# A change to a kernel

A Trainium2 kernel in Tile. Each change is traced through the code before it is run; then its result is given, and at the end why.

## The inputs

From the reference program:

~~~python
D_MODEL = 1024
BATCH = 1
SEQ = 1024
DEPTH = 1
DEC_BATCH = 1
DEC_SEQ = 32
PAST_LEN = 128
CHUNK = 64
N_PAST_CHUNKS = 8
ATT_HEADS = 8
ATT_HEAD_DIM = 64
ATT_WIDTH = ATT_HEADS * ATT_HEAD_DIM
MAX_REL = 256
REL_SIZE = MAX_REL + CHUNK
M_HEADS = 4
M_HEAD_DIM = 128
M_WIDTH = M_HEADS * M_HEAD_DIM
CONV_W = 4
D_FF = -(-8 * D_MODEL // (3 * 256)) * 256
IN_WIDTH = 3 * ATT_WIDTH + 4 * M_WIDTH + 2 * M_HEADS + 2 * D_MODEL
EPS = 1e-6
NEG = -1e30
kernel_name = 'hybrid_stream_bandattn_mlstm_step'
_drawn_inputs = setup_inputs
def setup_inputs(seed: int = 0) -> dict:
    key = jax.random.key(seed)
    ks = jax.random.split(key, 32)
    f32 = jnp.float32
    D = D_MODEL
    def nrm(k, shape, scale):
        return jax.random.normal(k, shape, f32) * scale
    pc = min(N_PAST_CHUNKS * CHUNK, PAST_LEN)
    b_if = jnp.concatenate([
        nrm(ks[14], (DEPTH, M_HEADS), 0.1),
        jnp.linspace(3.0, 6.0, M_HEADS, dtype=f32)[None, :] + nrm(ks[15], (DEPTH, M_HEADS), 0.1),
    ], axis=-1)
    return {
        'x_prompt': nrm(ks[0], (BATCH, SEQ, D), 1.0),
        'x_sample': nrm(ks[1], (DEC_BATCH, DEC_SEQ, D), 1.0),
        'cache_k': nrm(ks[2], (DEPTH, DEC_BATCH, pc, ATT_HEADS, ATT_HEAD_DIM), 1.0),
        'cache_v': nrm(ks[3], (DEPTH, DEC_BATCH, pc, ATT_HEADS, ATT_HEAD_DIM), 1.0),
        'state_conv': nrm(ks[4], (DEPTH, DEC_BATCH, CONV_W - 1, 2 * M_WIDTH), 1.0),
        'state_C': nrm(ks[5], (DEPTH, DEC_BATCH, M_HEADS, M_HEAD_DIM, M_HEAD_DIM), 1.0),
        'state_n': nrm(ks[6], (DEPTH, DEC_BATCH, M_HEADS, M_HEAD_DIM), 1.0),
        'state_m': nrm(ks[7], (DEPTH, DEC_BATCH, M_HEADS), 1.0),
        'c_prompt': nrm(ks[8], (BATCH, D), 1.0),
        'c_sample': nrm(ks[9], (DEC_BATCH, D), 1.0),
        'w_ada': nrm(ks[10], (DEPTH, D, 6 * D), 0.5 * D ** -0.5),
        'b_ada': nrm(ks[11], (DEPTH, 6 * D), 0.02),
        'g_mix': 1.0 + nrm(ks[12], (DEPTH, D), 0.02),
        'w_in': nrm(ks[13], (DEPTH, D, IN_WIDTH), D ** -0.5),
        'b_if': b_if,
        'conv_w': nrm(ks[16], (DEPTH, CONV_W, 2 * M_WIDTH), CONV_W ** -0.5),
        'conv_b': nrm(ks[17], (DEPTH, 2 * M_WIDTH), 0.02),
        'rel_bias': nrm(ks[18], (DEPTH, ATT_HEADS, REL_SIZE), 0.5),
        'mh_gain': 1.0 + nrm(ks[19], (DEPTH, M_WIDTH), 0.02),
        'w_br_att': nrm(ks[20], (DEPTH, ATT_WIDTH, D), ATT_WIDTH ** -0.5),
        'w_br_mlstm': nrm(ks[21], (DEPTH, M_WIDTH, D), M_WIDTH ** -0.5),
        'w_out': nrm(ks[22], (DEPTH, D, D), D ** -0.5),
        'g_ffn': 1.0 + nrm(ks[23], (DEPTH, D), 0.02),
        'w_gate_up': nrm(ks[24], (DEPTH, D, 2 * D_FF), D ** -0.5),
        'w_down': nrm(ks[25], (DEPTH, D_FF, D), D_FF ** -0.5),
        'g_final': 1.0 + nrm(ks[26], (D,), 0.02),
    }
def setup_inputs(seed=0):
    import zlib
    import numpy as np
    out = dict(_drawn_inputs(seed))
    spreads = {}
    factors = {'cache_k': 3.1, 'rel_bias': 4.908, 'mh_gain': 28.668, 'g_ffn': 8.0, 'g_final': 7.47}
    for name, (base, spread) in spreads.items():
        noise = np.random.default_rng([zlib.crc32(name.encode()), seed]).standard_normal(out[name].shape)
        drawn = base * np.exp(spread * noise) if base else spread * noise
        out[name] = jnp.asarray(drawn.astype(out[name].dtype))
    for name, factor in factors.items():
        out[name] = (out[name] * factor).astype(out[name].dtype)
    return out
~~~

## The kernel

This version passes the check below. Parts that the changes do not touch are left out, as marked.

~~~python
from contextlib import ExitStack
import concourse.bass as bass
import concourse.tile as tile
from concourse import mybir
from concourse.masks import make_identity
from concourse._compat import with_exitstack
F32 = mybir.dt.float32
F32R = mybir.dt.float32r
BF16 = mybir.dt.bfloat16
AF = mybir.ActivationFunctionType
ALU = mybir.AluOpType
ENG = mybir.EngineType
PSUM = bass.MemoryType.PSUM
DRAM = bass.MemoryType.DRAM
P = 128
D = 1024
S = 1024
TS = 32
T = S + TS
NT = 352
TILES = [(0, NT), (NT, 2 * NT), (2 * NT, 3 * NT)]
KD = D // P
H = 8
DH = 64
MH = 4
DFF = 2816
NF = DFF // P
EPS = 1e-6
BIG = 1e30
WIN = 640
FLEN = 767
NB = 9
NC = NB * MH
QA, KA, VA, QM, KM, VM, OM, GT, GA, GM = 0, 512, 1024, 1536, 2048, 2560, 3072, 3584, 3592, 4616
R_ADA, R_GMIX, R_GFFN, R_GAIN, R_CW, R_CB, R_C = 0, 48, 56, 64, 68, 100, 108
PASSES = ((0, 0), (1, 0), (0, 1))
def col_segments(lo, hi):
    out = []
    if lo < S:
        out.append((0, lo, min(hi, S)))
    if hi > S:
        out.append((1, max(lo, S), hi))
    return out
class Weights:
    def __init__(self):
        self.blocks = []
        self.loaded = self.split_n = self.done = 0
    def add(self, block):
        self.blocks.append(block)
    def advance(self):
        blocks = self.blocks
        n = len(blocks)
        while self.done < n and blocks[self.done][2] == 0:
            self.done += 1
        while True:
            if self.split_n < min(n, self.done + 2) and self.split_n < self.loaded:
                x = blocks[self.split_n]
                x[3] = x[1](x[3])
                self.split_n += 1
            elif self.loaded < min(n, self.split_n + 3):
                x = blocks[self.loaded]
                x[3] = x[0]()
                self.loaded += 1
            else:
                return
    def use(self, w):
        self.advance()
        assert any(w is x for x in self.blocks[self.done:self.split_n])
        return w[3]
    def used(self, w):
        w[2] -= 1
class Side:
    def __init__(self):
        self.jobs = []
        self.later = []
    def start(self, gen, steps, ticks):
        job = [gen, steps / ticks, 0.0]
        self.jobs.append(job)
        return job
    def step(self, job):
        try:
            next(job[0])
            return True
        except StopIteration:
            self.jobs.remove(job)
            return False
    def tick(self):
        for job in list(self.jobs):
            job[2] += job[1]
            while job[2] >= 1.0 and job in self.jobs:
                job[2] -= 1.0
                self.step(job)
    def drain(self, job):
        while job in self.jobs:
            self.step(job)
    def flush(self):
        todo, self.later = self.later, []
        for fn in todo:
            fn()
# ... lines 100 to 109 left out
):
# ... lines 111 to 116 left out
    cp = ctx.enter_context(tc.tile_pool(name="const", bufs=1))
    slots = ctx.enter_context(tc.tile_pool(name="slots", bufs=16))
    wraw = ctx.enter_context(tc.tile_pool(name="wraw", bufs=3))
    wsp = ctx.enter_context(tc.tile_pool(name="wsp", bufs=2))
    tmp = ctx.enter_context(tc.tile_pool(name="tmp", bufs=4))
    dr = ctx.enter_context(tc.tile_pool(name="scratch", bufs=1, space=DRAM))
    mm = ctx.enter_context(tc.tile_pool(name="mm", bufs=3, space=PSUM))
    ps = ctx.enter_context(tc.tile_pool(name="ps", bufs=1, space=PSUM))
# ... lines 125 to 127 left out
    def nm(s):
        uid[0] += 1
        return f"{s}_{uid[0]}"
    def slot(shape, dt=F32):
        return slots.tile(shape, dt, tag="s", name=nm("s"))
    def tmpt(shape=(P, T), dt=F32):
        return tmp.tile(list(shape), dt, tag="t", name=nm("t"))
    def mmt():
        return mm.tile([P, 512], F32, tag="mm", name=nm("mm"))
    def ps_s():
        return ps.tile([P, 1024], F32, tag="S", name=nm("psS"))
    def ps_t():
        return ps.tile([P, 1024], F32, tag="PT", name=nm("psT"))
    def ps_v():
        return ps.tile([P, 512], F32, tag="pv", name=nm("psV"))
    def f(ap):
        return ap.bitcast(F32)
    side = Side()
    W = Weights()
    ident = cp.tile([P, P], F32, name="ident")
    make_identity(nc, ident)
    ones = cp.tile([P, 2], F32, name="ones")
    pool.memset(ones, 1.0)
    mhalf = cp.tile([P, 16], F32, name="mhalf")
# ... lines 152 to 169 left out
    NR = R_C + 16
    cols = cp.tile([P, NR], F32, name="cols")
    csil = cp.tile([P, 2, KD], F32, name="csil")
    csr = cp.tile([P, KD, 4], F32R, name="csr")
    def param_cols():
        pt = ps_v()
        pe.transpose(pt[:, :NR], prow[:NR], ident[:NR, :NR])
        dve.tensor_copy(cols, pt[:, :NR])
        act.activation(csil, cols[:, R_C:R_C + 16].rearrange("p (c k) -> p c k", c=2), AF.Silu)
        csk = csil.rearrange("p c k -> p k c")
        dve.tensor_copy(csr[:, :, 0:2], csk)
        dve.tensor_tensor(csr[:, :, 2:4], csk, f(csr[:, :, 0:2]), op=ALU.subtract)
    def bc2(ap):
        return ap.unsqueeze(1).to_broadcast([P, 2, KD])
    def bcast_cols(dst, col, widths, base):
        at, i = base, 0
        while i < len(widths):
            pt = mmt()
            o, start = 0, at
            while i < len(widths) and o + widths[i] <= 512:
                n = widths[i]
                pe.matmul(pt[:, o:o + n], col[:n, i:i + 1].to_broadcast([n, P]), ident[:n, :n],
# ... lines 192 to 196 left out
    ssq = cp.tile([P, NB], F32, name="ssq")
    pool.memset(ssq, 1.0)
    rstd = cp.tile([P, NB], F32, name="rstd")
    xres = dr.tile([KD, P, T], F32, name="xres")
# ... lines 201 to 205 left out
    def square_sum(i):
        n = P if i < 8 else TS
        src = xtok[i] if i < 8 else xsm
        junk = tmpt((P, D), BF16)
        dve.tensor_tensor_reduce(junk[:n], src, src, 1.0, 0.0, ALU.mult, ALU.add, ssq[:n, i:i + 1])
    def x_transposes(g, j):
        pt = mmt()
        for i in range(4):
            pe.transpose(pt[:, i * P:(i + 1) * P], xtok[g * 4 + i][:, j * P:(j + 1) * P], ident)
        act.activation(xTs[j][:, g * 512:(g + 1) * 512], pt, AF.Copy)
# ... lines 216 to 227 left out
    pool.tensor_scalar(ssq, ssq, 1.0 / D, EPS, op0=ALU.mult, op1=ALU.add)
    pool.tensor_tensor(rstd, ssq, mhalf[:, :NB], op=ALU.pow)
    param_cols()
    RB = tmpt()
# ... lines 232 to 247 left out
    for b in range(2):
        act.activation(arow[:, b * 1024:(b + 1) * 1024], psA[b][:4], AF.Copy)
    pt = ps_v()
    for b in range(16):
        pe.transpose(pt[:, 4 * b:4 * b + 4], arow[:, b * P:(b + 1) * P], ident[:4, :4])
    acol = cp.tile([P, 64], F32, name="acol")
    dve.tensor_copy(acol, pt[:, :64])
    ac3 = acol.rearrange("p (b c) -> p c b", c=4)
    amod = cp.tile([P, 2, 16], F32, name="amod")
    dve.tensor_tensor(amod, ac3[:, 0:2], ac3[:, 2:4], op=ALU.add)
    sh1 = cp.tile([P, 2, KD], F32, name="sh1")
    s1 = cp.tile([P, 2, KD], F32, name="s1")
# ... lines 260 to 264 left out
    def first_h(j):
        h = slot([P, 2, T], F32R)
        hp = tmpt()
        for c, a, b in col_segments(0, T):
            act.activation(h[:, 0, a:b], xTs[j][:, a:b], AF.Identity, bias=sh1[:, c, j:j + 1],
                           scale=s1[:, c, j:j + 1])
            pool.tensor_scalar(hp[:, a:b], xTs[j][:, a:b], s1[:, c, j:j + 1], sh1[:, c, j:j + 1],
                               op0=ALU.mult, op1=ALU.add)
        dve.tensor_tensor(h[:, 1], hp, f(h[:, 0]), op=ALU.subtract)
        hs.append(h)
    def weight(parts, nk, uses=3, cuts=1):
        def load():
            raw = wraw.tile([P, KD, P], F32, tag="wraw", name=nm("wraw"))
            k = 0
            for src in parts:
                n = src.shape[0] // P
                sp.dma_start(raw[:, k:k + n], src.rearrange("(k p) c -> p k c", p=P))
                k += n
            return raw
        def split(raw):
            wt = wsp.tile([P, 2, KD, P], F32R, tag="wsp", name=nm("wsp"))
            for c in range(cuts):
                ks = slice(c * nk // cuts, (c + 1) * nk // cuts)
                act.activation(wt[:, 0, ks], raw[:, ks], AF.Copy)
                eng = pool if cuts > 1 else dve
                eng.tensor_tensor(wt[:, 1, ks], raw[:, ks], f(wt[:, 0, ks]), op=ALU.subtract)
            return wt
        return [load, split, uses, None]
    def unit(w, w0, xt, lo, hi, last=True):
        wt = W.use(w)
        pt = mmt()
        n = len(xt)
        for k in range(n):
            for q, (a, b) in enumerate(PASSES):
                pe.matmul(pt[:, :hi - lo], wt[:, a, w0 + k], xt[k][:, b, lo:hi],
                          start=(k == 0 and q == 0), stop=(k == n - 1 and q == 2))
            if k == n // 2:
                side.flush()
            if k % 2 == 1:
                side.tick()
        if last:
            W.used(w)
        return pt[:, :hi - lo]
    def split_to(dst, src, lo, hi):
        act.activation(dst[:, 0, lo:hi], src, AF.Copy)
        dve.tensor_tensor(dst[:, 1, lo:hi], src, f(dst[:, 0, lo:hi]), op=ALU.subtract)
    gp_cm = tc.tile_pool(name="gates", bufs=1)
    gp = gp_cm.__enter__()
    att_cm = tc.tile_pool(name="att", bufs=2)
    ap_ = att_cm.__enter__()
    ya_d = dr.tile([4, P, T], F32, name="ya_d")
    rb_d = dr.tile([H, P, FLEN], F32, name="rb_d")
    g_d = dr.tile([16, P, T], F32, name="g_d")
    m_d = dr.tile([NC, P], F32, name="m_d")
    def w_cols(c0):
        return weight([w_in[:, c0:c0 + P]], KD)
    plan = []
    att_q, att_k, att_v, vst_t, kf_t, vf_t = {}, {}, {}, {}, {}, {}
    def k_block(hp):
        w = w_cols(KA + hp * P)
        def run():
            kt = att_k[hp] = slot([P, 2, T], F32R)
            kf = ap_.tile([P, T - 512], F32, tag="kf", name=nm("kf"), bufs=1)
            for lo, hi in TILES:
                pt = unit(w, 0, hs, lo, hi)
                split_to(kt, pt, lo, hi)
                a = max(lo, 512)
                if a < hi:
                    act.activation(kf[:, a - 512:hi - 512], pt[:, a - lo:], AF.Copy)
            W.advance()
            side.later.append(lambda: k_tail(hp, kf))
        run.w = w
        return run
    def k_tail(hp, kf):
        pt = mmt()
        for i in range(4):
            pe.transpose(pt[:, i * P:(i + 1) * P], kf[:, i * P:(i + 1) * P], ident)
        put_tokens(pt, new_k_p, hp)
        pt = mmt()
        pe.transpose(pt[:TS, :P], kf[:, 512:], ident)
        stg = ap_.tile([P, 4, P], F32, tag="stg", name=nm("stg"), bufs=2)
        dve.tensor_copy(stg[:TS, 0], pt[:TS, :P])
        sp.dma_start(new_k_s[0, 0].rearrange("t h d -> t (h d)")[:, hp * P:(hp + 1) * P], stg[:TS, 0])
    def put_tokens(pt, out, hp):
        stg = ap_.tile([P, 4, P], F32, tag="stg", name=nm("stg"), bufs=2)
        act.activation(stg, pt.rearrange("p (i c) -> p i c", i=4), AF.Copy)
        sp.dma_start(out[0, 0].rearrange("(i p) h d -> p i (h d)", p=P)[:, :, hp * P:(hp + 1) * P], stg)
    def v_block(hp):
        w = w_cols(VA + hp * P)
        def run():
            vf = tmpt()
            for lo, hi in TILES:
                pt = unit(w, 0, hs, lo, hi)
                act.activation(vf[:, lo:hi], pt, AF.Copy)
            W.advance()
            side.later.append(lambda: v_tail(hp, vf))
        run.w = w
        return run
    def v_tail(hp, vf):
        vt = att_v[hp] = slot([P, 2, KD, P], F32R)
        vst = vst_t[hp] = ap_.tile([TS, 2, P], F32R, tag="vst", name=nm("vst"))
# ... lines 366 to 374 left out
        pt = mmt()
        pe.transpose(pt[:TS, :P], vf[:, S:T], ident)
        stg = ap_.tile([P, 4, P], F32, tag="stg", name=nm("stg"), bufs=2)
# ... lines 378 to 381 left out
    def q_block(hp):
        w = w_cols(QA + hp * P)
        def run():
            qt = att_q[hp] = slot([P, 2, T], F32R)
            for lo, hi in TILES:
                pt = unit(w, 0, hs, lo, hi)
                act.activation(qt[:, 0, lo:hi], pt, AF.Copy, scale=DH ** -0.5)
                dve.scalar_tensor_tensor(qt[:, 1, lo:hi], pt, DH ** -0.5, f(qt[:, 0, lo:hi]),
                                         op0=ALU.mult, op1=ALU.subtract)
        run.w = w
        return run
    def gate_block(g, j):
        w = w_cols((GA, GM)[g] + j * P)
        def run():
            raw = tmpt()
            for lo, hi in TILES:
                pt = unit(w, 0, hs, lo, hi)
                act.activation(raw[:, lo:hi], pt, AF.Copy)
            sp.dma_start(g_d[2 * j + g], raw)
        run.w = w
        return run
    ckv_t = []
    def cache_kv():
# ... lines 405 to 410 left out
        pt = mmt()
# ... lines 412 to 419 left out
    def rel_bias_tile(h):
        bt = ap_.tile([P, WIN], F32, tag="bias", name=nm("bias"))
        base = rb_d[h]
        sp.dma_start(bt, bass.AP(base.tensor, base.offset + 127, [[FLEN - 1, P], [1, WIN]]))
        pool.memset(bt[0:64, 576:640], -BIG)
        pool.memset(bt[64:128, 0:64], -BIG)
        return bt
    def attention(hp):
# ... lines 428 to 432 left out
        def scores(it):
# ... lines 434 to 439 left out
            st = ap_.tile([P, WIN], F32, tag="st", name=nm("st"), bufs=3)
            mx = ap_.tile([P, 4], F32, tag="mx", name=nm("mx"), bufs=4)
            if qi < 8:
                n, q0 = P, qi * P
                k0 = max(0, q0 - 512)
                w = q0 + P - k0
                parts = [(0, 0, w)] if w <= 512 else [(0, 0, w // 2), (512, w // 2, w)]
                for o, a, b in parts:
                    for q, (x, y) in enumerate(PASSES):
                        pe.matmul(sc[:, o:o + b - a], qt[hd, x, q0:q0 + P], kt[hd, y, k0 + a:k0 + b],
                                  start=(q == 0), stop=(q == 2))
                so, bi, sv = st[:, :w], bt[:, WIN - w:], sc[:, :w]
                if len(parts) == 2:
                    so = so.rearrange("p (a b) -> p a b", a=2)
                    bi = bi.rearrange("p (a b) -> p a b", a=2)
                    sv = sc.rearrange("p (a b) -> p a b", a=2)[:, :, :w // 2]
            else:
                n, w = TS, P + TS
                for q, (x, y) in enumerate(PASSES):
# ... lines 459 to 466 left out
        def normalise(st, mx, n, w):
            dve.reciprocal(mx[:n, 3:4], mx[:n, 2:3])
            pool.tensor_scalar(st[:n, :w], st[:n, :w], mx[:n, 3:4], 1.0, op0=ALU.mult, op1=ALU.mult)
        def transposed(st, n, w):
            pT = ps_t()
            pv = ap_.tile([P, 2, WIN], F32R, tag="pT", name=nm("pT"))
            if n == P:
                for b in range(w // P):
                    pe.transpose(pT[:, b * P:(b + 1) * P], st[:, b * P:(b + 1) * P], ident)
                cuts = [(P, 0, w)]
            else:
                pe.transpose(pT[:, :TS], st[:TS, :P], ident[:TS, :TS])
                pe.transpose(pT[:TS, TS:2 * TS], st[:TS, P:w], ident[:TS, :TS])
# ... lines 480 to 483 left out
        def low_part(pT, pv, cuts):
            for m, a, b in cuts:
                dve.tensor_tensor(pv[:m, 1, a:b], pT[:m, a:b], f(pv[:m, 0, a:b]), op=ALU.subtract)
        def values(it, pv, w):
            hh, qi = it
            hd = slice(hh * DH, (hh + 1) * DH)
            if qi % 4 == 0:
                yps[0] = ps_v()
            yp = yps[0]
            if qi < 8:
# ... lines 494 to 500 left out
                if qi % 4 == 3:
                    act.activation(yaT[hd, q0 - 384:q0 + P], yp[:DH], AF.Copy)
            else:
                c0 = (2 * hp + hh) * DH
                for q, (x, y) in enumerate(PASSES):
# ... lines 506 to 509 left out
        items = [(hh, qi) for hh in range(2) for qi in range(9)]
        n = len(items)
        sts, pvs = {}, {}
        for i in range(n + 3):
            if 0 <= i - 2 < n:
                st, mx, m, w = sts.pop(i - 2)
                pT, pv, cuts = transposed(st, m, w)
                pvs[i - 2] = (pv, w)
# ... lines 518 to 523 left out
            if 0 <= i - 3:
                values(items[i - 3], *pvs.pop(i - 3))
            yield
        sp.dma_start(ya_d[hp], yaT)
        if "ya" in dbg:
            sp.dma_start(dbg["ya"][hp], yaT)
    ATT_STEPS = 21
    GT9 = gp.tile([P, NB, 8], F32, name="gates9")
    bif = gp.tile([P, 8], F32, name="bif")
    scol = gp.tile([P, 24], F32, name="scol")
    vms = gp.tile([TS, 2, 2, P + 1], F32, name="vms")
    gw = gp.tile([P, 6, NC], F32, name="gw")
    gt = gp.tile([NC, 7, P], F32, name="gt")
    mrow = gp.tile([1, 4, NC], F32, name="mrow")
    mcol = gp.tile([NC, 2], F32, name="mcol")
    wc = gp.tile([P, 4, NC], F32, name="wc")
    ncv = gp.tile([P, 6, KD], F32, name="ncv")
    tri = gp.tile([P, P], F32, name="tri")
    maskbig = gp.tile([P, P], F32, name="maskbig")
# ... lines 543 to 556 left out
        pt = mmt()
# ... lines 558 to 560 left out
    def vm_block(pr):
        wd = 256 + (8 if pr == 0 else 0)
        def load():
            raw = slot([P, KD, 264])
            sp.dma_start(raw[:, :, :256],
                         w_in[:, VM + pr * 256:VM + (pr + 1) * 256].rearrange("(k p) c -> p k c", p=P))
            if pr == 0:
                sp.dma_start(raw[:, :, 256:264], w_in[:, GT:GT + 8].rearrange("(k p) c -> p k c", p=P))
            return raw
        def split(raw):
            wh, wl = slot([P, KD, 264], F32R), slot([P, KD, 264], F32R)
            act.activation(wh[:, :, :wd], raw[:, :, :wd], AF.Copy)
            dve.tensor_tensor(wl[:, :, :wd], raw[:, :, :wd], f(wh[:, :, :wd]), op=ALU.subtract)
            return wh, wl
        w = [load, split, NB, None]
        def run():
            vp = vm[pr] = slot([P, 8, 2, P + 1])
            pool.memset(vp[:, :, :, P:P + 1], 1.0)
            for i in range(NB):
                whl = W.use(w)
                n = P if i < 8 else TS
                pt = mmt()
                for k in range(KD):
                    for q, (a, b) in enumerate(PASSES):
                        pe.matmul(pt[:n, :wd], hs[k][:, a, i * P:i * P + n], whl[b][:, k, :wd],
                                  start=(k == 0 and q == 0), stop=(k == KD - 1 and q == 2))
                    if k == KD // 2:
                        side.flush()
                    if k % 2 == 1:
                        side.tick()
                W.used(w)
                dst = vp[:, i, :, :P] if i < 8 else vms[:, pr, :, :P]
                act.activation(dst, pt[:n, :256].rearrange("p (h c) -> p h c", h=2), AF.Copy)
                if pr == 0:
                    dve.tensor_tensor(GT9[:n, i], pt[:n, 256:264], bif[:n], op=ALU.add)
            W.advance()
            if pr == 0:
                gate_jobs.append(side.start(gate_math(), 1, 1))
        run.w = w
        return run
    gate_jobs = []
    def gcol(i):
        return gw[:, i].rearrange("p (b h) -> p b h", b=NB)
    def gate_math():
        fx = GT9[:, :, 4:8]
# ... lines 606 to 615 left out
        dve.tensor_tensor(z2, z, z, op=ALU.mult)
        yield
        dve.tensor_scalar(acc, z2, 1.0 / 17.0, 1.0 / 15.0, op0=ALU.mult, op1=ALU.add)
        for c in (13, 11, 9, 7, 5, 3, 1):
            dve.tensor_tensor(acc, acc, z2, op=ALU.mult)
            dve.tensor_scalar(acc, acc, 1.0 / c, None, op0=ALU.add)
            yield
        dve.tensor_tensor(acc, acc, z, op=ALU.mult)
        yield
        dve.tensor_scalar(acc, acc, 2.0, None, op0=ALU.mult)
        dve.scalar_tensor_tensor(lf, fx, 0.0, acc, op0=ALU.min, op1=ALU.subtract)
        yield
        dve.memset(gw[32:64, 0, 32:36], 0.0)
        dve.memset(gw[64:128, 0, 32:36], 0.0)
        pt = mmt()
        pe.matmul(pt[:, :NC], tri, gw[:, 0], start=True, stop=True)
        dve.tensor_copy(gw[:, 4], pt[:, :NC])
        yield
        dve.tensor_tensor(cs, GT9[:, :, 0:4], bcs, op=ALU.subtract)
        yield
        dve.memset(gw[32:64, 5, 32:36], -BIG)
        dve.memset(gw[64:128, 5, 32:36], -BIG)
        pt = mmt()
        pe.transpose(pt[:NC, 0:P], gw[:, 5], ident)
        pe.transpose(pt[:NC, P:2 * P], gw[:, 4], ident)
        dve.tensor_copy(gt[:, 0:2], pt[:NC, :2 * P].rearrange("p (a t) -> p a t", a=2))
        yield
        cT, bT, PM, M, WI, EN, WS = (gt[:, i] for i in range(7))
        dve.tensor_tensor_scan(PM, cT, cT, -3.0e38, op0=ALU.max, op1=ALU.max)
        yield
        pt = mmt()
        pe.transpose(pt[:1, 0:NC], PM[:, P - 1:P], ident[:NC, :NC])
        pe.transpose(pt[:1, 64:64 + NC], bT[:, P - 1:P], ident[:NC, :NC])
        dve.tensor_copy(mrow[:, 0], pt[:1, 0:NC])
        yield
        dve.tensor_copy(mrow[:, 1], pt[:1, 64:64 + NC])
        yield
        dve.memset(mrow[:, 3, 0:4], 0.0)
        sp.dma_start(mrow[:, 3, 32:36], state_m[0])
        for h in range(MH):
            dve.tensor_tensor_scan(mrow[:, 2, h:32:4], mrow[:, 0, h:32:4], mrow[:, 1, h:32:4], 0.0,
                                   op0=ALU.max, op1=ALU.add)
        dve.tensor_copy(mrow[:, 3, 4:32], mrow[:, 2, 0:28])
        yield
        dve.tensor_tensor(mrow[:, 2, 32:36], mrow[:, 0, 32:36], mrow[:, 3, 32:36], op=ALU.max)
        yield
        dve.tensor_tensor(mrow[:, 2, 32:36], mrow[:, 2, 32:36], mrow[:, 1, 32:36], op=ALU.add)
        yield
        sp.dma_start(new_m_p[0], mrow[:, 2, 28:32])
        sp.dma_start(new_m_s[0], mrow[:, 2, 32:36])
        pt = mmt()
        pe.matmul(pt[:NC, 0:1], mrow[:, 3], ones[:1, 0:1], start=True, stop=True)
        dve.tensor_copy(mcol[:, 0:1], pt[:NC, 0:1])
        yield
        dve.tensor_scalar(M, PM, mcol[:, 0:1], None, op0=ALU.max)
        sp.dma_start(m_d, M)
        dve.tensor_scalar(mcol[:, 1:2], M[:, P - 1:P], -1.0, None, op0=ALU.mult)
        act.activation(WI, M, AF.Exp, bias=mcol[:, 0:1], scale=-1.0)
        yield
        dve.tensor_tensor(EN, M, bT, op=ALU.add)
        yield
        act.activation(EN, EN, AF.Exp, scale=-1.0)
        yield
        act.activation(WS, cT, AF.Exp, bias=mcol[:, 1:2])
        yield
        dve.tensor_scalar(WS, WS, P ** -0.5, None, op0=ALU.mult)
        pt = mmt()
        for i, r in enumerate((WI, EN, WS)):
            pe.transpose(pt[:, i * NC:(i + 1) * NC], r, ident[:NC, :NC])
        pe.matmul(pt[:, 3 * NC:4 * NC], WI[:, P - 1:P].to_broadcast([NC, P]), ident[:NC, :NC],
                  start=True, stop=True)
        dve.tensor_copy(wc, pt[:, :4 * NC].rearrange("p (a c) -> p a c", a=4))
        yield
    def conv_block(b):
        w = w_cols(QM + b * P)
        def run():
            h = b % MH
            if qk[h] is None:
                qk[h] = slot([P, 2, T])
            xin = tmpt((P, 3 + S + 3 + TS))
            pool.memset(xin[:, 0:3], 0.0)
            pool.tensor_copy(xin[:, S + 3:S + 6], scol[:, b::8])
            for lo, hi in TILES:
                pt = unit(w, 0, hs, lo, hi)
                for c, x, y in col_segments(lo, hi):
                    act.activation(xin[:, x + 3 + 3 * c:y + 3 + 3 * c], pt[:, x - lo:y - lo], AF.Copy)
            W.advance()
            conv_jobs.append(side.start(conv_tail(b, xin, qk[h][:, b // 4]), 5, 10))
        run.w = w
        return run
    conv_jobs = []
    def conv_tail(b, xin, dst):
        cuts = ((dst[:, 0:S], 0, S), (dst[:, S:T], S + 3, TS))
# ... lines 709 to 712 left out
        pool.tensor_copy(ncv[:, 3:6, b], xin[:, S + 3 + TS:])
        yield
        for j in range(1, 4):
            for o, x0, n in cuts:
                dve.scalar_tensor_tensor(o, xin[:, x0 + j:x0 + j + n],
                                         cols[:, R_CW + 8 * j + b:R_CW + 8 * j + b + 1], o,
                                         op0=ALU.mult, op1=ALU.add)
            yield
        act.activation(dst, dst, AF.Silu)
        yield
    mp_t = []
    def mlstm(pr):
        mp = mp_t[0]
        h0 = 2 * pr
        C = mp.tile([P, 2, P + 1], F32, tag="C", name=nm("C"), bufs=3)
        pool.memset(C, 0.0)
        st = {"C": C}
        hT = slot([P, 2, T])
        hm_n[pr] = hT
        def state_out(C, oc, on):
            for hh in range(2):
                sp.dma_start(oc[0, 0, h0 + hh], C[:, hh, :P])
                sp.dma_start(on[0, 0, h0 + hh:h0 + hh + 1].rearrange("o d -> d o"), C[:, hh, P:P + 1])
        def first(i):
            n = P if i < 8 else TS
            t0 = i * P
            mb = mp.tile([P, 2, P], F32, tag="mb", name=nm("mb"), bufs=3)
            r0 = i * 4 + h0
            src = m_d[r0:r0 + 2]
            sp.dma_start(mb, bass.AP(src.tensor, src.offset, [[0, P], [P, 2], [1, P]]))
            pa = ps_s()
            for hh in range(2):
                pe.matmul(pa[:n, hh * P:hh * P + n], qk[h0 + hh][:, 1, t0:t0 + n], qk[h0 + hh][:, 0, t0:t0 + n],
                          start=True, stop=True)
                pe.transpose(pa[:n, 512 + hh * P:512 + (hh + 1) * P], qk[h0 + hh][:, 1, t0:t0 + n], ident)
            Wt = mp.tile([P, 2, P], F32, tag="W", name=nm("W"), bufs=3)
            for hh in range(2):
                r = r0 + hh
                dve.scalar_tensor_tensor(Wt[:n, hh, :n], mb[:n, hh, :n], gw[:n, 5, r:r + 1], maskbig[:n, :n],
                                         op0=ALU.subtract, op1=ALU.max)
            act.activation(Wt[:n, :, :n], Wt[:n, :, :n], AF.Exp, scale=-1.0)
            kw = mp.tile([P, 2, P], F32, tag="kw", name=nm("kw"))
            for hh in range(2):
                r = r0 + hh
                act.activation(kw[:n, hh], pa[:n, 512 + hh * P:512 + (hh + 1) * P], AF.Copy,
                               scale=wc[:n, 2, r:r + 1])
            return pa, Wt, kw, n, t0
        def weigh(pa, Wt, n):
            sv = pa[:n, :256].rearrange("p (h t) -> p h t", h=2)[:, :, :n]
            dve.scalar_tensor_tensor(Wt[:n, :, :n], sv, P ** -0.5, Wt[:n, :, :n], op0=ALU.mult, op1=ALU.mult)
        def second(i, Wt, kw, n, t0):
            if i == 8:
                state_out(st["C"], new_C_p, new_n_p)
                C = st["C"] = mp.tile([P, 2, P + 1], F32, tag="C", name=nm("C"), bufs=3)
                for hh in range(2):
                    sp.dma_start(C[:, hh, :P], state_C[0, 0, h0 + hh])
                    sp.dma_start(C[:, hh, P:P + 1], state_n[0, 0, h0 + hh:h0 + hh + 1].rearrange("o d -> d o"))
            C = st["C"]
            v = vm[pr][:, i] if i < 8 else vms[:, pr]
            r0 = i * 4 + h0
            pn, pc = ps_t(), ps_v()
            for hh in range(2):
                pe.matmul(pn[:n, 512 + hh * 129:512 + (hh + 1) * 129], qk[h0 + hh][:, 0, t0:t0 + n], C[:, hh],
                          start=True, stop=True)
            for hh in range(2):
                pe.matmul(pc[:, hh * 129:(hh + 1) * 129], kw[:n, hh], v[:n, hh], start=True, stop=True)
            for hh in range(2):
                pe.matmul(pn[:n, hh * 129:(hh + 1) * 129], Wt[:n, hh, :n], v[:n, hh], start=True, stop=True)
            num = mp.tile([P, 2, P + 1], F32, tag="num", name=nm("num"), bufs=3)
            for hh in range(2):
                r = r0 + hh
                act.activation(num[:n, hh], pn[:n, 512 + hh * 129:512 + (hh + 1) * 129], AF.Copy,
                               scale=wc[:n, 0, r:r + 1])
            Cn = mp.tile([P, 2, P + 1], F32, tag="C", name=nm("C"), bufs=3)
            for hh in range(2):
                r = r0 + hh
                dve.scalar_tensor_tensor(Cn[:, hh], C[:, hh], wc[:, 3, r:r + 1], pc[:, hh * 129:(hh + 1) * 129],
                                         op0=ALU.mult, op1=ALU.add)
            st["C"] = Cn
            dve.tensor_tensor(num[:n], num[:n], pn[:n, :258].rearrange("p (h c) -> p h c", h=2), op=ALU.add)
            dn = mp.tile([P, 4, 2], F32, tag="dn", name=nm("dn"), bufs=3)
            den = num[:n, :, P]
            dve.scalar_tensor_tensor(dn[:n, 0], den, -1.0, den, op0=ALU.mult, op1=ALU.max)
            dve.tensor_tensor(dn[:n, 0], dn[:n, 0], wc[:n, 1, r0:r0 + 2], op=ALU.max)
            dve.reciprocal(dn[:n, 1], dn[:n, 0])
            sq = mp.tile([P, P], F32, tag="sq", name=nm("sq"))
            for hh in range(2):
                act.activation(sq[:n], num[:n, hh, :P], AF.Square, scale=dn[:n, 1, hh:hh + 1],
                               accum_out=dn[:n, 2, hh:hh + 1])
            pool.tensor_scalar(dn[:n, 2], dn[:n, 2], 1.0 / P, EPS, op0=ALU.mult, op1=ALU.add)
            pool.tensor_tensor(dn[:n, 3], dn[:n, 2], mhalf[:n, 0:2], op=ALU.pow)
            return num, dn
        def third(num, dn, n, t0):
            pt = ps_v()
            for hh in range(2):
                dve.tensor_scalar(num[:n, hh, :P], num[:n, hh, :P], dn[:n, 1, hh:hh + 1], dn[:n, 3, hh:hh + 1],
                                  op0=ALU.mult, op1=ALU.mult)
                pe.transpose(pt[:, hh * P:hh * P + n], num[:n, hh, :P], ident[:n, :n])
            for hh in range(2):
                act.activation(hT[:, hh, t0:t0 + n], pt[:, hh * P:hh * P + n], AF.Copy,
                               scale=cols[:, R_GAIN + h0 + hh:R_GAIN + h0 + hh + 1])
        a, b = {}, {}
        for i in range(NB + 2):
            if i < NB:
                a[i] = first(i)
            if 0 <= i - 2:
                num, dn, n, t0 = b.pop(i - 2)
                third(num, dn, n, t0)
            yield
            if i < NB:
                weigh(a[i][0], a[i][1], a[i][3])
            if 0 <= i - 1 < NB:
                _, Wt, kw, n, t0 = a.pop(i - 1)
                b[i - 1] = second(i - 1, Wt, kw, n, t0) + (n, t0)
            yield
        state_out(st["C"], new_C_s, new_n_s)
    ML_STEPS = 2 * (NB + 2)
    amod2 = cp.tile([P, 4, 2, KD], F32, name="amod2")
    gt1, sh2, s2, gt2 = (amod2[:, i] for i in range(4))
    def ada_rest():
        for ch in range(8):
            ac = tmpt((P, 2, 512))
            for k in range(KD):
                wa = gp.tile([P, 512], F32, tag="wa", name=nm("wa"), bufs=2)
                sp.dma_start(wa, w_ada[k * P:(k + 1) * P, 2 * D + ch * 512:2 * D + (ch + 1) * 512])
                for c in range(2):
                    if k == 0:
                        dve.tensor_scalar(ac[:, c], wa, csil[:, c, 0:1], None, op0=ALU.mult)
                    else:
                        dve.scalar_tensor_tensor(ac[:, c], wa, csil[:, c, k:k + 1], ac[:, c],
                                                 op0=ALU.mult, op1=ALU.add)
                yield
            pt = mmt()
            for c in range(2):
                for j in range(4):
                    o = c * 4 + j
                    pe.matmul(pt[:, o:o + 1], ac[:, c, j * P:(j + 1) * P], ones[:, 0:1], start=True, stop=True)
            r0 = R_ADA + 2 * KD + ch * 4
            dve.tensor_tensor(amod2[:, ch // 2, :, (ch % 2) * 4:(ch % 2 + 1) * 4],
                              pt[:, :8].rearrange("p (c k) -> p c k", c=2),
                              cols[:, r0:r0 + 4].unsqueeze(1).to_broadcast([P, 2, 4]), op=ALU.add)
            yield
        dve.tensor_scalar(s2, s2, 1.0, None, op0=ALU.add)
        dve.tensor_tensor(s2, s2, bc2(cols[:, R_GFFN:R_GFFN + KD]), op=ALU.mult)
    ADA_STEPS = 72
    om = [None, None]
    ym, ya = [], []
    def om_block(b):
        w = w_cols(OM + b * P)
        def run():
            if b % 2 == 0:
                om[b // 2] = slot([P, 2, T])
            for lo, hi in TILES:
                pt = unit(w, 0, hs, lo, hi)
                act.activation(om[b // 2][:, b % 2, lo:hi], pt, AF.Copy)
        run.w = w
        return run
    def branch_operands():
        for b in range(4):
            o = om[b // 2][:, b % 2]
            act.activation(o, o, AF.Sigmoid)
            dve.tensor_tensor(o, o, hm_n[b // 2][:, b % 2], op=ALU.mult)
            y = slot([P, 2, T], F32R)
            yield
            split_to(y, o, 0, T)
            ym.append(y)
            yield
        if "ym" in dbg:
            for h in range(MH):
                sp.dma_start(dbg["ym"][h], om[h // 2][:, h % 2])
        for b in range(4):
            raw = tmpt()
            sp.dma_start(raw, ya_d[b])
            y = slot([P, 2, T], F32R)
            split_to(y, raw, 0, T)
            ya.append(y)
            yield
    BR_STEPS = 12
    def chain(*gens):
        for g in gens:
            yield from g
    def b_qkv(hp):
        return [k_block(hp), v_block(hp), q_block(hp)]
    gates = [(g, j) for j in range(KD) for g in range(2)]
    def b_gates(a, b):
        return [gate_block(g, j) for g, j in gates[a:b]]
    def mix(a, b):
        out = []
        for i, x in enumerate(a):
            out.append(x)
            out += b[i * len(b) // len(a):(i + 1) * len(b) // len(a)]
        return out
    def open_mls():
        att_cm.__exit__(None, None, None)
        mls_cm = tc.tile_pool(name="mls", bufs=2)
        mp_t.append(mls_cm.__enter__())
        mp_t.append(mls_cm)
    def after_mls():
        pt = mmt()
        pe.transpose(pt[:48, :P], ncv, ident)
        ncr = tmpt((48, P))
        dve.tensor_copy(ncr, pt[:48, :P])
        sp.dma_start(new_conv_p[0, 0].rearrange("j (r c) -> (j r) c", c=P), ncr[0:24])
        sp.dma_start(new_conv_s[0, 0].rearrange("j (r c) -> (j r) c", c=P), ncr[24:48])
    nothing = lambda: None
    segs = [
        (nothing, b_qkv(0), None, 0),
        (nothing, mix(b_qkv(1), b_gates(0, 2)), lambda: attention(0), ATT_STEPS),
        (nothing, mix(b_qkv(2), b_gates(2, 4)), lambda: attention(1), ATT_STEPS),
        (nothing, mix(b_qkv(3), b_gates(4, 6)), lambda: attention(2), ATT_STEPS),
        (mlstm_setup, [vm_block(0), conv_block(0), conv_block(4), conv_block(1), conv_block(5)],
         lambda: attention(3), ATT_STEPS),
        (open_mls, [vm_block(1), conv_block(2), conv_block(6), conv_block(3), conv_block(7)],
         lambda: mlstm(0), ML_STEPS),
        (after_mls, [om_block(b) for b in range(4)] + b_gates(6, 16),
         lambda: chain(mlstm(1), branch_operands()), ML_STEPS + BR_STEPS + 2),
    ]
    for _, blocks, _, _ in segs:
        for run in blocks:
            W.add(run.w)
    w_merge = [weight([w_bra[:, j * P:(j + 1) * P], w_brm[:, j * P:(j + 1) * P]], KD) for j in range(KD)]
    parts = [TILES[:2], TILES[2:]]
    w_o = [[weight([w_out[:, j * P:(j + 1) * P]], KD, len(p), 3 - len(p)) for j in range(KD)] for p in parts]
    groups = [range(0, 6), range(6, 12), range(12, 17), range(17, 22)]
    w_f, w_d = {}, {}
    for gi, grp in enumerate(groups):
        for fb in grp:
            w_f[fb] = (weight([w_gu[:, fb * P:(fb + 1) * P]], KD),
                       weight([w_gu[:, DFF + fb * P:DFF + (fb + 1) * P]], KD))
        for pi, p in enumerate(parts if gi == len(groups) - 1 else [TILES]):
            for j in range(KD):
                w_d[gi, pi, j] = weight([w_down[grp[0] * P:(grp[-1] + 1) * P, j * P:(j + 1) * P]], len(grp), len(p))
    for w in w_merge + w_o[0] + w_o[1]:
        W.add(w)
    for gi, grp in enumerate(groups):
        for fb in grp:
            W.add(w_f[fb][0])
            W.add(w_f[fb][1])
        for pi in range(2 if gi == len(groups) - 1 else 1):
            for j in range(KD):
                W.add(w_d[gi, pi, j])
    W.advance()
    cache_kv()
    for j in range(KD):
        first_h(j)
    if "h" in dbg:
        for j in range(KD):
            for c in range(2):
                sp.dma_start(dbg["h"][j, :, c], f(hs[j][:, c]))
    for i, (before, blocks, gen, steps) in enumerate(segs):
        before()
        job = None
        if i == 1:
            ada = side.start(ada_rest(), ADA_STEPS, 330)
        if gen is not None:
            job = side.start(gen(), steps, 12 * len(blocks) - 4)
        for run in blocks:
            run()
        for c in conv_jobs + gate_jobs:
            side.drain(c)
        if job:
            side.drain(job)
    side.drain(ada)
    side.flush()
    mp_t[1].__exit__(None, None, None)
    gp_cm.__exit__(None, None, None)
    x2p = ctx.enter_context(tc.tile_pool(name="x2p", bufs=1))
    x2 = [x2p.tile([P, T], F32, name=f"x2_{j}") for j in range(KD)]
    merged = []
    for j in range(KD):
        ga, gm = tmpt(), tmpt()
        sp.dma_start(ga, g_d[2 * j])
        sp.dma_start(gm, g_d[2 * j + 1])
        sp.dma_start(x2[j], xres[j])
# ... lines 987 to 999 left out
    def modulate(j, lo, hi):
        hp = x2p.tile([P, NT], F32, tag="sl", name=nm("hp"), bufs=4)
        for c, a, b in col_segments(lo, hi):
            hv = hp[:, a - lo:b - lo]
            dve.scalar_tensor_tensor(hv, x2[j][:, a:b], s2[:, c, j:j + 1], rb2[:, a:b], op0=ALU.mult, op1=ALU.mult)
            act.activation(h2[j][:, 0, a:b], hv, AF.Identity, bias=sh2[:, c, j:j + 1])
            dve.scalar_tensor_tensor(h2[j][:, 1, a:b], hv, sh2[:, c, j:j + 1], f(h2[j][:, 0, a:b]),
                                     op0=ALU.add, op1=ALU.subtract)
    def second_norm(tiles):
        a0, a1 = tiles[0][0], tiles[-1][1]
        subs = [(a, min(a + P, a1)) for a in range(a0, a1, P)]
        pt = ps_v()
        rs = x2p.tile([P, 2, 8], F32, tag="rs", name=nm("rs"), bufs=2)
        dve.memset(rs[:, 0], 1.0)
# ... lines 1014 to 1020 left out
        for j in range(KD):
            if len(h2) <= j:
                h2.append(slot([P, 2, T], F32R))
            for lo, hi in tiles:
                modulate(j, lo, hi)
                yield
    for pi, tiles in enumerate(parts):
        if pi == 1:
            job = side.start(second_norm(parts[0]), 18, 24)
        for j in range(KD):
            for lo, hi in tiles:
# ... lines 1032 to 1037 left out
                else:
                    sq = x2p.tile([P, NT], F32, tag="sl", name=nm("sq2"), bufs=4)
                    act.activation(sq, x2[j][:, lo:hi], AF.Square)
                    pool.tensor_tensor(ss[:, lo:hi], ss[:, lo:hi], sq, op=ALU.add)
        if pi == 1:
            side.drain(job)
    if "x2" in dbg:
        for j in range(KD):
# ... lines 1046 to 1048 left out
    def finish(a, b):
        n = b - a
        py = ps_s() if (a // P) % 2 == 0 else ps_t()
        for j in range(KD):
            pe.transpose(py[:n, j * P:(j + 1) * P], x2[j][:, a:b], ident)
        st = x2p.tile([P, 2], F32, tag="fst", name=nm("fst"), bufs=2)
        y = tmpt((P, D))
        act.activation(y[:n], py[:n], AF.Square, accum_out=st[:n, 0:1])
        pool.tensor_scalar(st[:n, 0:1], st[:n, 0:1], 1.0 / D, EPS, op0=ALU.mult, op1=ALU.add)
        pool.tensor_tensor(st[:n, 1:2], st[:n, 0:1], mhalf[:n, 0:1], op=ALU.pow)
        dve.scalar_tensor_tensor(y[:n], py[:n], st[:n, 1:2], gB[:n], op0=ALU.mult, op1=ALU.mult)
        sp.dma_start(y_prompt[0, a:b] if a < S else y_sample[0], y[:n])
    def finish_some(ranges):
        for a, b in ranges:
            finish(a, b)
            yield
    def gate_unit(fb, t):
        lo, hi = t
        pg = unit(w_f[fb][0], 0, h2, lo, hi)
        sl = x2p.tile([P, NT], F32, tag="sl", name=nm("sl"), bufs=4)
        act.activation(sl, pg, AF.Silu)
        return sl
    def up_unit(fb, t, sl, at):
        lo, hi = t
        pu = unit(w_f[fb][1], 0, h2, lo, hi)
        dve.tensor_tensor(sl, pu, sl, op=ALU.mult)
        split_to(at, sl, lo, hi)
    for gi, grp in enumerate(groups):
        acts = []
        for fb in grp:
            at = slot([P, 2, T], F32R)
            if fb == 0:
                job = side.start(second_norm(parts[1]), 10, 14)
                sl = [gate_unit(fb, t) for t in TILES[:2]]
                for t, x in zip(TILES[:2], sl):
                    up_unit(fb, t, x, at)
                side.drain(job)
                up_unit(fb, TILES[2], gate_unit(fb, TILES[2]), at)
            else:
                sl = [gate_unit(fb, t) for t in TILES]
                for t, x in zip(TILES, sl):
                    up_unit(fb, t, x, at)
            acts.append(at)
        last = gi == len(groups) - 1
        for pi, part in enumerate(parts if last else [TILES]):
            if pi == 1:
                job = side.start(finish_some([(i * P, (i + 1) * P) for i in range(5)]), 5, 20)
            for j in range(KD):
                for lo, hi in part:
# ... lines 1098 to 1101 left out
            if pi == 1:
                side.drain(job)
    for _ in finish_some([(i * P, (i + 1) * P) for i in range(5, 8)] + [(S, T)]):
        pass
_INS = ["x_prompt", "x_sample", "cache_k", "cache_v", "state_conv", "state_C", "state_n", "state_m",
        "c_prompt", "c_sample", "w_ada", "b_ada", "g_mix", "w_in", "b_if", "conv_w", "conv_b", "rel_bias",
        "mh_gain", "w_br_att", "w_br_mlstm", "w_out", "g_ffn", "w_gate_up", "w_down", "g_final"]
_KV = (1, 1, 512, H, DH)
_OUTS = [(1, S, D), (1, TS, D), _KV, _KV, (1, 1, 3, D), (1, 1, MH, P, P), (1, 1, MH, P), (1, 1, MH),
         (1, 1, TS, H, DH), (1, 1, TS, H, DH), (1, 1, 3, D), (1, 1, MH, P, P), (1, 1, MH, P), (1, 1, MH)]
def kernel(**inputs):
# ... lines 1113 to 1119 left out
    for name in _INS:
# ... lines 1121 to 1125 left out
        args.append(nc.dram_tensor(f"in_{name}_dram", a.shape, _mybir.dt.from_np(a.dtype), kind="ExternalInput").ap())
    for i, shape in enumerate(_OUTS):
        args.append(nc.dram_tensor(f"out_{i}_dram", shape, F32, kind="ExternalOutput").ap())
    with _tile.TileContext(nc) as tc:
        hybrid_stream_step(tc, *args)
    r = _run(nc, [arrays], core_ids=[0])
    return tuple(r.results[0][f"out_{i}_dram"] for i in range(len(_OUTS)))
~~~

## The check

Each version is built for the chip and then run in the instruction-level simulator with its race detector on. The run must end, and the outputs must be finite and agree with the reference within bounds. A version can fail by a data race, a semaphore race, a deadlock, NaN or inf, wrong values, a read of memory that it has not written, or a refusal by the build. The simulator fills memory that was never written with NaN and refuses most reads of bytes that still belong to an earlier tile. Tile gives a tile its slot at its first write; tiles of one tag take their slots in the order in which the code first writes them, while other ready work may be reordered; a deadlock over slots is found when the kernel is built.

## Change 1, to the kernel above

~~~diff
--- before.py
+++ after.py
@@ -73,8 +73,8 @@
     def __init__(self):
         self.jobs = []
         self.later = []
-    def start(self, gen, steps, ticks):
-        job = [gen, steps / ticks, 0.0]
+    def start(self, gen, steps, ticks, delay=0):
+        job = [gen, steps / ticks, -delay * steps / ticks]
         self.jobs.append(job)
         return job
     def step(self, job):
@@ -627,6 +627,7 @@
         yield
         dve.memset(gw[32:64, 0, 32:36], 0.0)
         dve.memset(gw[64:128, 0, 32:36], 0.0)
+        yield
         pt = mmt()
         pe.matmul(pt[:, :NC], tri, gw[:, 0], start=True, stop=True)
         dve.tensor_copy(gw[:, 4], pt[:, :NC])
@@ -635,6 +636,7 @@
         yield
         dve.memset(gw[32:64, 5, 32:36], -BIG)
         dve.memset(gw[64:128, 5, 32:36], -BIG)
+        yield
         pt = mmt()
         pe.transpose(pt[:NC, 0:P], gw[:, 5], ident)
         pe.transpose(pt[:NC, P:2 * P], gw[:, 4], ident)
@@ -642,6 +644,7 @@
         yield
         cT, bT, PM, M, WI, EN, WS = (gt[:, i] for i in range(7))
         dve.tensor_tensor_scan(PM, cT, cT, -3.0e38, op0=ALU.max, op1=ALU.max)
+        yield
         yield
         pt = mmt()
         pe.transpose(pt[:1, 0:NC], PM[:, P - 1:P], ident[:NC, :NC])
@@ -663,6 +666,7 @@
         yield
         sp.dma_start(new_m_p[0], mrow[:, 2, 28:32])
         sp.dma_start(new_m_s[0], mrow[:, 2, 32:36])
+        yield
         pt = mmt()
         pe.matmul(pt[:NC, 0:1], mrow[:, 3], ones[:1, 0:1], start=True, stop=True)
         dve.tensor_copy(mcol[:, 0:1], pt[:NC, 0:1])
@@ -679,6 +683,7 @@
         act.activation(WS, cT, AF.Exp, bias=mcol[:, 1:2])
         yield
         dve.tensor_scalar(WS, WS, P ** -0.5, None, op0=ALU.mult)
+        yield
         pt = mmt()
         for i, r in enumerate((WI, EN, WS)):
             pe.transpose(pt[:, i * NC:(i + 1) * NC], r, ident[:NC, :NC])
@@ -724,6 +729,8 @@
     def mlstm(pr):
         mp = mp_t[0]
         h0 = 2 * pr
+        for job in conv_jobs + gate_jobs:
+            side.drain(job)
         C = mp.tile([P, 2, P + 1], F32, tag="C", name=nm("C"), bufs=3)
         pool.memset(C, 0.0)
         st = {"C": C}
@@ -778,7 +785,7 @@
                 pe.matmul(pc[:, hh * 129:(hh + 1) * 129], kw[:n, hh], v[:n, hh], start=True, stop=True)
             for hh in range(2):
                 pe.matmul(pn[:n, hh * 129:(hh + 1) * 129], Wt[:n, hh, :n], v[:n, hh], start=True, stop=True)
-            num = mp.tile([P, 2, P + 1], F32, tag="num", name=nm("num"), bufs=3)
+            num = mp.tile([P, 2, P + 1], F32, tag="num", name=nm("num"), bufs=4)
             for hh in range(2):
                 r = r0 + hh
                 act.activation(num[:n, hh], pn[:n, 512 + hh * 129:512 + (hh + 1) * 129], AF.Copy,
@@ -802,23 +809,28 @@
             pool.tensor_scalar(dn[:n, 2], dn[:n, 2], 1.0 / P, EPS, op0=ALU.mult, op1=ALU.add)
             pool.tensor_tensor(dn[:n, 3], dn[:n, 2], mhalf[:n, 0:2], op=ALU.pow)
             return num, dn
-        def third(num, dn, n, t0):
-            pt = ps_v()
+        def scaled(num, dn, n):
             for hh in range(2):
                 dve.tensor_scalar(num[:n, hh, :P], num[:n, hh, :P], dn[:n, 1, hh:hh + 1], dn[:n, 3, hh:hh + 1],
                                   op0=ALU.mult, op1=ALU.mult)
+        def third(num, n, t0):
+            pt = ps_v()
+            for hh in range(2):
                 pe.transpose(pt[:, hh * P:hh * P + n], num[:n, hh, :P], ident[:n, :n])
             for hh in range(2):
                 act.activation(hT[:, hh, t0:t0 + n], pt[:, hh * P:hh * P + n], AF.Copy,
                                scale=cols[:, R_GAIN + h0 + hh:R_GAIN + h0 + hh + 1])
-        a, b = {}, {}
-        for i in range(NB + 2):
+        a, b, c = {}, {}, {}
+        for i in range(NB + 3):
             if i < NB:
                 a[i] = first(i)
-            if 0 <= i - 2:
+            if 0 <= i - 3:
+                third(*c.pop(i - 3))
+            yield
+            if 0 <= i - 2 < NB:
                 num, dn, n, t0 = b.pop(i - 2)
-                third(num, dn, n, t0)
-            yield
+                scaled(num, dn, n)
+                c[i - 2] = (num, n, t0)
             if i < NB:
                 weigh(a[i][0], a[i][1], a[i][3])
             if 0 <= i - 1 < NB:
@@ -826,7 +838,7 @@
                 b[i - 1] = second(i - 1, Wt, kw, n, t0) + (n, t0)
             yield
         state_out(st["C"], new_C_s, new_n_s)
-    ML_STEPS = 2 * (NB + 2)
+    ML_STEPS = 2 * (NB + 3)
     amod2 = cp.tile([P, 4, 2, KD], F32, name="amod2")
     gt1, sh2, s2, gt2 = (amod2[:, i] for i in range(4))
     def ada_rest():
@@ -841,7 +853,7 @@
                     else:
                         dve.scalar_tensor_tensor(ac[:, c], wa, csil[:, c, k:k + 1], ac[:, c],
                                                  op0=ALU.mult, op1=ALU.add)
-                yield
+                    yield
             pt = mmt()
             for c in range(2):
                 for j in range(4):
@@ -854,7 +866,7 @@
             yield
         dve.tensor_scalar(s2, s2, 1.0, None, op0=ALU.add)
         dve.tensor_tensor(s2, s2, bc2(cols[:, R_GFFN:R_GFFN + KD]), op=ALU.mult)
-    ADA_STEPS = 72
+    ADA_STEPS = 136
     om = [None, None]
     ym, ya = [], []
     def om_block(b):
@@ -907,7 +919,8 @@
         mls_cm = tc.tile_pool(name="mls", bufs=2)
         mp_t.append(mls_cm.__enter__())
         mp_t.append(mls_cm)
-    def after_mls():
+    def conv_rows():
+        yield
         pt = mmt()
         pe.transpose(pt[:48, :P], ncv, ident)
         ncr = tmpt((48, P))
@@ -924,8 +937,8 @@
          lambda: attention(3), ATT_STEPS),
         (open_mls, [vm_block(1), conv_block(2), conv_block(6), conv_block(3), conv_block(7)],
          lambda: mlstm(0), ML_STEPS),
-        (after_mls, [om_block(b) for b in range(4)] + b_gates(6, 16),
-         lambda: chain(mlstm(1), branch_operands()), ML_STEPS + BR_STEPS + 2),
+        (nothing, [om_block(b) for b in range(4)] + b_gates(6, 16),
+         lambda: chain(mlstm(1), conv_rows(), branch_operands()), ML_STEPS + BR_STEPS + 3),
     ]
     for _, blocks, _, _ in segs:
         for run in blocks:
@@ -963,13 +976,13 @@
         before()
         job = None
         if i == 1:
-            ada = side.start(ada_rest(), ADA_STEPS, 330)
+            ada = side.start(ada_rest(), ADA_STEPS, 400)
         if gen is not None:
-            job = side.start(gen(), steps, 12 * len(blocks) - 4)
+            ticks = sum(4 * run.w[2] for run in blocks)
+            delay = 13 if i >= 5 else 0
+            job = side.start(gen(), steps, ticks - delay - 4, delay)
         for run in blocks:
             run()
-        for c in conv_jobs + gate_jobs:
-            side.drain(c)
         if job:
             side.drain(job)
     side.drain(ada)
~~~

### Trace

1. Hunks in order.
   - `Side.start` gains `delay`, and `job[2]` starts at `-delay * steps / ticks`.
   - `gate_math`: five extra `yield`s, four of them ahead of `pt = mmt()` after its inputs, one doubled after the scan. Touches `gw`, `gt`, `mrow`, `wc`, tag `mm`.
   - `mlstm`: drains `conv_jobs + gate_jobs` at its first step.
   - Tag `num` goes from 3 to 4 buffers.
   - `third` is split into `scaled` and `third`, the loop runs `NB + 3` trips, and there is a new dict `c`. `ML_STEPS` = 24.
   - `ada_rest` yields inside the `c` loop, and `ADA_STEPS` = 136.
   - `after_mls` becomes the generator `conv_rows`, chained between `mlstm(1)` and `branch_operands()`.
   - The segment loop has new tick counts, a delay of 13 for `i >= 5`, and no drain of conv and gate jobs at segment end.

2. `start`. In segment 5, `run.w[2]` is 9 for `vm_block(1)` and 3 for each of four conv blocks, so `ticks` = 36 + 48 = 84. The counts have not been decremented yet, because `W.used` runs only inside the blocks. `start` receives 84 - 13 - 4 = 67, so the rate is 24/67 = 0.358 and the initial value is -4.66. It reaches 1.0 at tick 16. Segment 1 gives 60 - 4 = 56, as before. Segment 4 gives 80 where it had 56. Segment 6 gives 168 - 17 = 151 for 24 + 12 + 3 = 39 steps. No divisor is zero, and each generator is drained at the end anyway, so a rate changes interleaving only.

3. `gate_math`. Each added `yield` precedes an `mmt()` or follows the scan, so no new PSUM tile is held open across one. `pt` is still allocated, filled and copied as before. The `state_m` DMA, `mcol` and `wc` keep their order in the generator. Tile derives dependencies from accesses, and the tracing order within this generator is unchanged. Lines of this function are left out, but the diff does not touch them.

4. Does anything read conv or gate results before they are traced, now that the segment-end drain is gone?
   - `mlstm(0)` reads `qk[0]`, `qk[1]`, `gw`, `wc`, `m_d`, `vm[0]`. Its first step, at tick 16 of segment 5, runs `for job in conv_jobs + gate_jobs: side.drain(job)`. The list then holds conv tails 0, 4, 1, 5 and the gate job. All are traced to the end before `first(0)`. Conv block 2 has not run, since `vm_block(1)` takes 36 ticks.
   - `mlstm(1)` reads `qk[2]`, `qk[3]`, written by conv tails 2, 6, 3, 7. All were started in segment 5, and its first step in segment 6 drains them. `vm[1]` and `vms[:, 1]` come from segment 5.
   - The readers are therefore traced after the writers.

5. Can the nested drain break Python? It runs inside `side.tick`, within the `mlstm` step. `tick` iterates over `list(self.jobs)` and tests `job in self.jobs`, so removals are tolerated. The drained generators are suspended, not executing, and `mlstm` is not in the drained list. `mp_t[0]` is filled by `open_mls` before either generator first runs.

6. Leftover jobs across `open_mls`. It exits pool `att` while conv tail 5 may be pending. The printed lines of `conv_tail` use `xin` (tag `t`), `cols`, `ncv` and `qk`, and `gate_math` uses `gp` and `mm`. Neither shown body names `ap_`. `attention(3)` is drained at the end of segment 4.

7. The mLSTM loop by hand.
   - i=0: `first(0)`, `weigh`.
   - i=1: `first(1)`, then `second(0)` sets `b[0]`.
   - i=2: `scaled(0)` sets `c[0] = (num, n, t0)`, then `second(1)`.
   - i=3: `third(*c.pop(0))`, `scaled(1)`, `second(2)`.
   - i=8: `third(5)`, `scaled(6)`, `second(7)`.
   - i=9: `second(8)`. i=10: `third(7)`, `scaled(8)` with n=32. i=11: `third(8)`, while `0 <= 9 < NB` is false, so there is no pop.
   - There are 12 trips and 24 yields. Every `hT` column range is written. `scaled` writes the in-place rows `[:n]` that `third` transposes, with the same arithmetic.

8. Tags in that loop. `num` k is created on trip k+1 and last read on trip k+3, before `second` makes k+2. At most three are live, against four buffers. `dn` k is last read by `scaled` on trip k+2, before the next creation, and has three. `pv` has one buffer: `third` fills and evacuates its tile before `second` takes `pc`. `S` is still read by `weigh` before the next `first`. Growth is 2·129·4 = 1032 bytes; `mls` sits where the `att` pool was, whose `st`, `bias` and `pT` alone are 7680 + 5120 + 10240 bytes, more than all of `mls` (about 17 KB). Space closes.

9. Slots, tag `s`, 16 buffers. Stretching `attention(3)` matters here. At the end of `conv_block(1)` (tick 72), `W.advance()` splits `vm_block(1)` and wants `wh` and `wl`. Live: `hs` 8, q3/k3/v3 3, the tile of `cache_kv` 1, `vm[0]` 1, raw 1, `qk[0]` 1 (`qk[1]` is first written later, by `conv_tail(1)`), making 15, perhaps 16 if the unseen `yaT` is a slot. Attention used to finish at tick 56; now about 19 of 21 steps are traced. Does `wl` (or `wh`) wait forever? It waits for q3/k3/v3 to be released. Their remaining readers need tags `st`, `mx`, `pT` and PSUM, with no new `s` tile, and do not read `wh`. The conv block 5 between them uses `wsp`. `tc.manual_schedule` keeps the traced order on PE, ACT, DVE and Pool, so nothing traced behind the blocked write on its engine passes it; but every `scores` call of `attention(3)` (up to i = 17) is traced by then, so q3 and k3 have their last readers ahead of it and free their slots. It costs a stall and forms no cycle.

10. Later slot counts. Segment 5: `hs` 8, `vm` 2, `qk` 2, `wh`/`wl` 2, `hT` 1 = 15; after the weights go, `qk[2]` and `qk[3]` also give 15. Segment 6: `hs` 8, `vm[1]`, two `qk`, `hT` 2, `om` 2 = 15. Then `ym` grows to 4 as old ones leave, and `ya` brings it to 16. That fits.

11. Tag `t`, four buffers: `ac`, two `xin`, possibly `yaT` make four. A release of `yaT` would depend on attention only. `ncr` in segment 6 is filled and sent at once.

12. `ada_rest`: 8·(16+1) = 136 yields. `wa` is read for both `c` before the next `wa` is made, with two buffers. It reaches its end within the 516 available ticks, and `side.drain(ada)` follows before `s2` is used.

13. `conv_rows` reads `ncv` after `mlstm(1)` finished, hence after all eight conv tails. `gp` exits later, after the drain. Its `mm` tile is copied immediately, while the unit's accumulation sits in another bank-sized tile.

14. Weighing. The riskiest new access is the read of `qk` and `wc` by `mlstm` without the segment-end drain, closed by the drain at the head of `mlstm`. The remaining doubt is slot pressure at tick 72, where the stall would turn into a cycle if no slot were freed by work traced ahead of the blocked write. The forecast is a pass.

Verdict before the run: it passes the check (chance of passing: 85 in 100).

### Result

The version passed the check.

## Why change 1 passed

A near version produced NaN or inf:

~~~text
NonfiniteError: mm_905_6682 has 768 nan elements, 12.5%
~~~

From that version to this one:

~~~diff
--- before.py
+++ after.py
@@ -920,5 +920,6 @@
         mp_t.append(mls_cm.__enter__())
         mp_t.append(mls_cm)
-    def after_mls():
+    def conv_rows():
+        yield
         pt = mmt()
         pe.transpose(pt[:48, :P], ncv, ident)
@@ -937,6 +938,6 @@
         (open_mls, [vm_block(1), conv_block(2), conv_block(6), conv_block(3), conv_block(7)],
          lambda: mlstm(0), ML_STEPS),
-        (after_mls, [om_block(b) for b in range(4)] + b_gates(6, 16),
-         lambda: chain(mlstm(1), branch_operands()), ML_STEPS + BR_STEPS + 2),
+        (nothing, [om_block(b) for b in range(4)] + b_gates(6, 16),
+         lambda: chain(mlstm(1), conv_rows(), branch_operands()), ML_STEPS + BR_STEPS + 3),
     ]
     for _, blocks, _, _ in segs:
~~~

The easiest place to break is the read of `ncv`. With the segment-end drain gone, `conv_tail(7)` is started after the last unit of segment 5 and gets no tick there. In the near version `after_mls` ran as segment 6's `before()`, so `pe.transpose(pt[:48, :P], ncv, ident)` was traced before that tail's first step, which holds `pool.tensor_copy(ncv[:, 3:6, b], ...)`.

The message fits exactly: the transpose fills 48·128 = 6144 elements, 12.5% of that is 768, or 6·128, the six `ncv` columns of one block. That block is likely 7: `conv_tail(3)` started 12 ticks earlier at half a step per tick, so it had taken 6 steps and its `ncv` copies were traced. The message does not name the block, and the writer of `ncv[:, 0:3]` is left out.

In the passing version `chain(mlstm(1), conv_rows(), branch_operands())` puts the read behind `mlstm(1)`, whose first step runs `for job in conv_jobs + gate_jobs: side.drain(job)`. All eight tails are traced by then. The chain order protects only together with the added `yield`, the sole one in `conv_rows`: it makes the function a generator, whose body waits until the chain reaches it. Without it, `conv_rows()` would run while the arguments of `chain` are built, before the drain in `mlstm(1)`, and would return None to `yield from`. The rule comes from the code: Tile orders conflicting accesses as traced, so a reader traced before the first write of the bytes it reads sees unwritten memory.

On a chip. No chip run of this version is shown, and a pass in the simulator leaves that open.

The trace in hindsight. The forecast was right. Step 13 decided it: `ncv` is read after `mlstm(1)`, "hence after all eight conv tails". Step 4 supplied the drain behind it, although step 14 named `qk` and `wc` as the riskiest read, not `ncv`. Step 9 is loose in one number: "about 19 of 21 steps are traced". At tick 72 the rate 21/80 gives 18.9, so 18 whole steps; its conclusion stands. Step 9 and step 11 rest on the unseen tile type of `yaT`, step 6 on the left-out lines of `conv_tail` and `gate_math`. The pass settles the slot doubt at tick 72 for the build: no cycle was found. The recounts of 67, 151, 39, 136, 516 and the mLSTM trips hold.

To carry over. When a drain of background generators is removed or moved, list every reader of what they write, including small output collectors such as `ncv`, and check that each is traced after a remaining drain. Check above all the job started last, which may not have taken a single step.
